# A change to a kernel

A Trainium2 kernel in Tile. Each change is traced through the code before it is run; then its result is given, and at the end why.

## The inputs

From the reference program:

~~~python
D_MODEL = 1024
BATCH = 1
SEQ = 256
DEPTH = 1
DEC_BATCH = 8
DEC_SEQ = 4
PAST_LEN = 2048
PAGE_SIZE = 128
N_META = 16
D_FF = 2816
CONV_A_WIDTH = 3
D_CONV_A = D_MODEL
SSM_EXPAND = 2
D_SSM = SSM_EXPAND * D_MODEL
SSM_HEAD_DIM = 64
SSM_HEADS = D_SSM // SSM_HEAD_DIM
SSM_GROUPS = 4
HEADS_PER_GROUP = SSM_HEADS // SSM_GROUPS
SSM_STATE = 128
SSM_CONV_WIDTH = 4
SSM_CHUNK = 128
D_XBC = D_SSM + 2 * SSM_GROUPS * SSM_STATE
PROJ_SPLITS = (D_CONV_A, D_CONV_A, D_CONV_A, D_SSM, D_XBC, SSM_HEADS, D_MODEL, D_MODEL)
D_IN_PROJ = 3 * D_CONV_A + D_SSM + D_XBC + SSM_HEADS + 2 * D_MODEL
EPS = 1e-6
kernel_name = "hybrid_shortconv_ssd_macaron_step"
_first_inputs = setup_inputs
_narrow_inputs = setup_inputs
~~~

The reference program's inputs, by name, type and shape:

~~~text
x_prompt: float32 [1, 256, 1024]
x_sample: float32 [8, 4, 1024]
state_conv_a: float32 [1, 8, 2, 1024]
state_ssm_conv: float32 [1, 8, 3, 3072]
state_ssm: float32 [1, 8, 32, 64, 128]
meta_tokens: float32 [16, 1024]
norm_ffn1: float32 [1, 1024]
ffn1_w_gu: float32 [1, 1024, 5632]
ffn1_w_down: float32 [1, 2816, 1024]
norm_mix: float32 [1, 1024]
w_in: float32 [1, 1024, 10272]
conv_a_w: float32 [1, 3, 1024]
w_a_out: float32 [1, 1024, 1024]
ssm_conv_w: float32 [1, 4, 3072]
ssm_conv_b: float32 [1, 3072]
dt_bias: float32 [1, 32]
a_log: float32 [1, 32]
d_skip: float32 [1, 32]
ssm_norm_w: float32 [1, 2048]
w_b_out: float32 [1, 2048, 1024]
w_o: float32 [1, 1024, 1024]
norm_ffn2: float32 [1, 1024]
ffn2_w_gu: float32 [1, 1024, 5632]
ffn2_w_down: float32 [1, 2816, 1024]
norm_final: float32 [1024]
~~~

## The kernel

This version passes the check below. Parts that the changes do not touch are left out, as marked.

~~~python
from contextlib import ExitStack
import numpy as np
import concourse.bass as bass
import concourse.tile as tile
from concourse import mybir
from concourse._compat import with_exitstack
F32 = mybir.dt.float32
F32R = mybir.dt.float32r
AF = mybir.ActivationFunctionType
ALU = mybir.AluOpType
P = 128
D = 1024
DC = D // P
FF = 2816
FC = FF // P
NM = 16
NP = 256
NB = 8
NT = 4
S0 = NM + NP
T = S0 + NB * NT
TM = T - NM
H = 32
HD = 64
G = 4
XC = 16
XBC = XC + 2 * G
EPS = 1e-6
UT = 8
V_N1, V_NM, V_N2, V_NF = 0, 8, 16, 24
V_CW = 32
V_CB = V_CW + 4 * XBC
V_AW = V_CB + XBC
V_DS = V_AW + 3 * DC
V_SN = V_DS + XC
# ... lines 36 to 38 left out
C_ID, C_TRI, C_GT, C_ONE, C_GTM, C_ONEM, C_GTS, C_TRIS, C_BM, C_MC = (
    0, 128, 256, 384, 512, 640, 768, 896, 928, 936)
NCONST = 938
def program():
# ... lines 43 to 59 left out
    run([("x", order[0]), ("x", order[1])], DC)
    for m in order[2:]:
        run([("x", m)], DC)
    run([("dt", 0)], DC)
    for m in range(XC):
        run([("x", m)], DC)
    for m in range(DC):
        for ph in ("ac", "ah", "ab"):
            run([(ph, m)], DC)
    for m in range(DC):
        run([("ga", m)], DC)
        run([("ya", m)], DC)
    for m in range(DC):
        run([("z", 2 * m)], DC)
        run([("z", 2 * m + 1)], DC)
        run([("gb", m)], DC)
    run([("yb", 0), ("yb", 1)], XC)
    for m in range(2, DC):
        run([("yb", m)], XC)
    run([("wo", 0), ("wo", 1)], DC)
    for m in range(2, DC):
        run([("wo", m)], DC)
# ... lines 82 to 84 left out
TILES = [e for e in PROGRAM if e[0] == "mm"]
NU = (len(TILES) + UT - 1) // UT
@with_exitstack
def tile_step(ctx: ExitStack, tc: tile.TileContext, wst: bass.AP, xT: bass.AP, vec: bass.AP,
              con: bass.AP, hist: bass.AP, hista: bass.AP, h0t: bass.AP, h0n: bass.AP,
              o_y: bass.AP, o_ca: bass.AP, o_cs: bass.AP, o_hp: bass.AP, o_hs: bass.AP):
    nc = tc.nc
    ctx.enter_context(tc.manual_schedule())
    te, act, dve, pool = nc.tensor, nc.scalar, nc.vector, nc.gpsimd
# ... lines 94 to 100 stand in the diff
        return st, st.enter_context(tc.tile_pool(name=name, bufs=1, side=side, reuse_waits="tile"))
    h_st, hp = opened("right", "hp1")
    h = hp.tile([P, DC, T], F32, name="h")
# ... lines 104 to 115 stand in the diff
        return V[:, c:c + 1]
# ... lines 117 to 127 stand in the diff
        while state["split"] < min(NU, upto):
            u = state["split"]
            w_dma(u + 1)
# ... lines 131 to 138 stand in the diff
    side = []
    clock = {"t": 0, "i": 0}
    def after(n, fn):
        due.append((clock["t"] + n, fn))
    def run_due(force=False):
        while True:
            ready = [d for d in due if force or d[0] <= clock["t"]]
            if not ready:
                return
            d = min(ready, key=lambda q: q[0])
            due.remove(d)
            d[1]()
    def side_step():
        while side:
            gen = side.pop(0)
            try:
                next(gen)
                side.append(gen)
# ... lines 157 to 167 left out
    def drive(ph_stop=None, m_stop=None):
        i = clock["i"]
        while i < len(PROGRAM):
# ... lines 171 to 173 left out
            if e[0] == "mm":
                _, ph, m, k, first, last = e
                t = clock["t"]
                u, s = divmod(t, UT)
                if s == 0:
                    w_dma(u + LD)
                    w_split(u + LS)
                c0, c1 = spans[ph]
                if first:
                    ps_t[ph, m] = psm.tile([P, 512], F32, name=f"ps_{ph}{m}", tag="m")
                o = ps_t[ph, m][:, :c1 - c0]
# ... lines 185 to 187 left out
                te.matmul(o, lhsT=wh, rhs=xh, start=first, stop=False)
                te.matmul(o, lhsT=wh, rhs=xl, start=False, stop=False)
                te.matmul(o, lhsT=wl, rhs=xh, start=False, stop=last)
                clock["t"] = t + 1
                run_due()
                if wanted["every"] and clock["t"] % wanted["every"] == 0:
                    side_step()
            else:
                _, ph, m = e
                c0, c1 = spans[ph]
# ... lines 198 to 217 stand in the diff
                                 op0=ALU.mult, op1=ALU.subtract)
    class Norm:
        def __init__(self, name, v0, c0, pl, split=True):
            self.name, self.v, self.c0, self.n, self.pl = name, v0, c0, T - c0, pl
            self.split = split
            self.r = rr[:, :self.n]
            self.acc = pl.tile([P, self.n], F32, name=name + "_acc", tag="nacc")
            if split:
                self.raw = [pl.tile([P, DC, self.n], F32R, name=name + q, tag="nraw" + q) for q in "hl"]
        def chunk(self, k):
# ... lines 228 to 250 stand in the diff
            return [q[:, k, c0:] for q in un]
    def ffn(i, norm, fp, hook):
        c0, n, nraw = norm.c0, norm.n, 2
        spans.update({"g" + i: (c0, T), "u" + i: (c0, T), "d" + i: (c0, T)})
        hh = fp.tile([P, FC, n], F32R, name="hh" + i)
        hl = fp.tile([P, FC, n], F32R, name="hl" + i)
        sg = {}
        def ev_g(j, ps):
            s = fp.tile([P, n], F32, name=f"sg{i}_{j}", tag="sg", bufs=2)
            if j < nraw:
                q = fp.tile([P, n], F32, name=f"sgr{i}_{j}", tag="hid", bufs=2)
                dve.tensor_tensor(out=q, in0=ps, in1=norm.r, op=ALU.mult)
                act.activation(s, q, AF.Silu)
            else:
                act.activation(s, ps, AF.Silu)
            sg[j] = s
        def ev_u(j, ps):
            s = sg.pop(j)
            q = fp.tile([P, n], F32, name=f"hid{i}_{j}", tag="hid", bufs=2)
            dve.tensor_tensor(out=q, in0=ps, in1=s, op=ALU.mult)
            if j < nraw:
                dve.tensor_tensor(out=q, in0=q, in1=norm.r, op=ALU.mult)
            act.activation(hh[:, j, :], q, AF.Copy)
            dve.tensor_tensor(out=hl[:, j, :], in0=q, in1=hh[:, j, :].bitcast(F32), op=ALU.subtract)
        def ev_d(m, ps):
            dve.scalar_tensor_tensor(out=h[:, m, c0:], in0=ps, scalar=0.5, in1=h[:, m, c0:],
                                     op0=ALU.mult, op1=ALU.add)
            hook(m)
# ... lines 279 to 292 stand in the diff
    drive("x")
    f_st.close()
    mix_st, mp = opened("left", "mix")
# ... lines 296 to 302 stand in the diff
    ocs = xp.tile([P, XBC, NB + 1, 3], F32, name="ocs")
    oca = mp.tile([P, DC, NB + 1, 2], F32, name="oca")
    pool.dma_start(hs_t, hist)
    pool.dma_start(ha_t, hista)
    for t in cb:
        pool.memset(t[:, 0:3], 0.0)
    ya = [mp.tile([P, DC, TM], F32R, name="ya" + q) for q in "hl"]
    yas = mp.tile([P, DC, TM], F32, name="yas")
    nraw = 4
    xorder = [e[2] for e in PROGRAM if e[0] == "ev" and e[1] == "x"]
    xpos = {m: i for i, m in enumerate(xorder)}
    CW = 3 + S0 + NB * 7
    CN = CW - 3
    AW = 2 + NP + NB * 6
    AN = AW - 2
    def blocks(t, a, w):
        return t[:, a:a + NB * w].rearrange("p (b w) -> p b w", w=w)
    def tails(t, a, w, keep):
# ... lines 321 to 327 stand in the diff
            dve.tensor_tensor(out=sb[:, :, 3:7], in0=blocks(ps, S0, NT), in1=blocks(nmx.r, S0, NT),
                              op=ALU.mult)
        else:
            act.activation(b[:, 3:3 + S0], ps[:, 0:S0], AF.Copy)
# ... lines 332 to 346 stand in the diff
        act.activation(t, ps, AF.Copy)
        acs[m] = t
    def ev_ah(m, ps):
        b = ab[m % 2]
        t = acs.pop(m)
        sb = blocks(b, 2 + NP, 6)
        pool.tensor_copy(sb[:, :, 0:2], ha_t[:, m])
        dve.tensor_tensor(out=b[:, 0:2 + NP], in0=ps[:, 0:2 + NP], in1=t[:, 0:2 + NP], op=ALU.mult)
        dve.tensor_tensor(out=sb[:, :, 2:6], in0=blocks(ps, 2 + NP, NT), in1=blocks(t, 2 + NP, NT), op=ALU.mult)
        pool.tensor_copy(oca[:, m], tails(b, NP, 6, 2))
        c = mp.tile([P, AW], F32, name=f"cva{m}", tag="cv", bufs=2)
        w = [vcol(V_AW + 3 * m + q) for q in range(3)]
        dve.tensor_scalar(out=c[:, :AN], in0=b[:, 0:AN], scalar1=w[0], scalar2=None, op0=ALU.mult)
        for q in range(1, 3):
            dve.scalar_tensor_tensor(out=c[:, :AN], in0=b[:, q:q + AN], scalar=w[q], in1=c[:, :AN],
                                     op0=ALU.mult, op1=ALU.add)
        acs[m] = c
    def ev_ab(m, ps):
        c = acs.pop(m)
        t = mp.tile([P, TM], F32, name=f"yat{m}", tag="act", bufs=2)
        dve.tensor_tensor(out=t[:, 0:NP], in0=ps[:, 0:NP], in1=c[:, 0:NP], op=ALU.mult)
        dve.tensor_tensor(out=blocks(t, NP, NT), in0=blocks(ps, NP, NT),
                          in1=blocks(c, 2 + NP, 6)[:, :, 0:NT], op=ALU.mult)
        act.activation(ya[0][:, m, :], t, AF.Copy)
        dve.tensor_tensor(out=ya[1][:, m, :], in0=t, in1=ya[0][:, m, :].bitcast(F32), op=ALU.subtract)
    gt = {}
    def ev_gate(pl, key):
        def ev(m, ps):
            t = pl.tile([P, TM], F32, name=f"{key}{m}", tag="act" if key == "ga" else "gb", bufs=2 if key == "ga" else DC)
            act.activation(t, ps, AF.Tanh, scale=0.5)
            gt[key, m] = t
        return ev
    def ev_ya(m, ps):
        dve.scalar_tensor_tensor(out=yas[:, m, :], in0=gt.pop(("ga", m)), scalar=1.0, in1=ps,
                                 op0=ALU.add, op1=ALU.mult)
    dt_box = {}
    handlers.update({"x": ev_x, "ac": ev_ac, "ah": ev_ah, "ab": ev_ab, "ga": ev_gate(mp, "ga"), "ya": ev_ya})
    handlers["dt"] = lambda m, ps: dt_box["fn"](ps)
    spans.update({"x": (0, T), "dt": (0, T), "ac": (NM - 2, T), "ah": (NM - 2, T), "ab": (NM, T),
                  "ga": (NM, T), "ya": (NM, T), "z": (NM, T), "gb": (NM, T), "yb": (NM, T), "wo": (NM, T)})
# ... lines 387 to 391 left out
    drive("x", xorder[nraw])
    run_due(True)
    hd = dram.tile([P, DC, T], F32, name="hd")
    pool.dma_start(hd, h)
    raw_st.close()
    h_st.close()
# ... lines 398 to 403 stand in the diff
    side += [ssd.prompt(), ssd.sample()]
    wanted["every"] = 2
    drive("z")
    wanted["every"] = 0
    flush_side()
    pool.dma_start(o_ca, oca)
    ssd_st.close()
    h_st, hp = opened("right", "hp2")
    h = hp.tile([P, DC, T], F32, name="h2")
    pool.dma_start(h, hd)
    yn_st, yp = opened("right", "yn")
# ... lines 415 to 421 stand in the diff
        q = yp.tile([P, TM], F32, name=f"ysq{m}", tag="ysq", bufs=4)
        act.activation(q, y, AF.Square)
        g, j = divmod(m, XC // G)
        if j == 0:
            gsq[g] = q
        elif j < 3:
            pool.tensor_tensor(out=gsq[g], in0=gsq[g], in1=q, op=ALU.add)
# ... lines 429 to 442 stand in the diff
    handlers.update({"z": ev_z, "gb": ev_gate(yp, "gb"), "yb": ev_yb})
    operands["yb"] = lambda m, k: (yn[0][:, k, :], yn[1][:, k, :])
    operands["wo"] = operands["ya"]
    drive("wo")
    run_due(True)
    yn_st.close()
    raw_st, rawp = opened("right", "raw2")
    n2 = Norm("n2", V_N2, NM, rawp)
    def ev_wo(m, ps):
        dve.tensor_tensor(out=h[:, m, NM:], in0=ps, in1=h[:, m, NM:], op=ALU.add)
        n2.chunk(m)
    handlers["wo"] = ev_wo
    drive("g2")
    n2.begin(6)
    mix_st.close()
    f_st, fp = opened("left", "f2")
# ... lines 459 to 465 stand in the diff
                                 op0=ALU.mult, op1=ALU.mult)
        nc.sync.dma_start(o_y[:, m, :], o)
    f_st.close()
    raw_st.close()
    h_st.close()
class Scan:
    def __init__(self, tc, pss, dram, xs, V, K, h0t, h0n, o_hp, o_hs):
        self.nc, self.pss, self.dram = tc.nc, pss, dram
        self.xs, self.V, self.K = xs, V, K
        self.h0t, self.h0n, self.o_hp, self.o_hs = h0t, h0n, o_hp, o_hs
        self.n = 0
    def ps(self, tag="s", bufs=None):
        self.n += 1
        return self.pss.tile([P, 512], F32, name=f"sps{self.n}", tag=tag, bufs=bufs)
    def t(self, name, shape, bufs=1, dt=F32, tag=None):
        self.n += 1
        return self.sp.tile(shape, dt, name=f"{name}_{self.n}", tag=tag or name, bufs=bufs)
    def steps(self, psd, xp, mp):
        nc, V, K = self.nc, self.V, self.K
        te, act, dve, pool = nc.tensor, nc.scalar, nc.vector, nc.gpsimd
        x, e, s, q = (xp.tile([P, T], F32, name="dt" + i) for i in "xesq")
        st = mp.tile([P, T], F32, name="dtst")
        an = mp.tile([P, 1], F32, name="an")
        dve.tensor_scalar(out=x, in0=psd, scalar1=V[:, V_DTB:V_DTB + 1], scalar2=None, op0=ALU.add)
        dve.scalar_tensor_tensor(out=e, in0=x, scalar=-1.0, in1=x, op0=ALU.mult, op1=ALU.min)
        act.activation(e, e, AF.Exp)
        act.activation(an, V[:, V_AL:V_AL + 1], AF.Exp)
        dve.tensor_scalar(out=s, in0=e, scalar1=2.0, scalar2=None, op0=ALU.add)
        dve.reciprocal(q, s)
# ... lines 495 to 497 left out
        for c in (13, 11, 9, 7, 5, 3):
            dve.scalar_tensor_tensor(out=q, in0=q, scalar=1.0 / c, in1=e, op0=ALU.add, op1=ALU.mult)
# ... lines 500 to 505 left out
    def setup(self):
        nc, K = self.nc, self.K
        te, act, dve, pool = nc.tensor, nc.scalar, nc.vector, nc.gpsimd
        st = self.st
        ident = K[:, C_ID:C_ID + P]
# ... lines 511 to 514 left out
        for i in range(4):
            src = st[:, i * P - (P - NM) * (i > 0):][:, :P] if i < 3 else rep
            te.transpose(p[:, i * P:(i + 1) * P], src, ident)
        self.dt = dt = self.t("dtt", [P, 4, H])
        self.da = da = self.t("dta", [P, 4, H])
        pv = p.rearrange("p (i c) -> p i c", i=4)
        dve.tensor_copy(dt, pv[:, :, 0:H])
        act.activation(da, pv[:, :, 64:64 + H], AF.Copy)
        yield
        p = self.ps()
        pv = p[:, 0:7 * H].rearrange("p (i c) -> p i c", c=H)
        te.matmul(pv[:, 0], lhsT=K[:, C_GTM:C_GTM + P], rhs=da[:, 0], start=True, stop=True)
        te.matmul(pv[:, 1], lhsT=K[:, C_GT:C_GT + P], rhs=da[:, 1], start=True, stop=True)
        te.matmul(pv[:, 2], lhsT=K[:, C_GT:C_GT + P], rhs=da[:, 2], start=True, stop=True)
        te.matmul(pv[:, 3], lhsT=K[0:32, C_GTS:C_GTS + P], rhs=da[0:32, 3], start=True, stop=True)
        te.matmul(pv[:, 4], lhsT=K[:, C_ONEM:C_ONEM + P], rhs=da[:, 0], start=True, stop=True)
        te.matmul(pv[:, 5], lhsT=K[:, C_ONE:C_ONE + P], rhs=da[:, 1], start=True, stop=True)
        te.matmul(pv[:, 6], lhsT=K[:, C_ONE:C_ONE + P], rhs=da[:, 2], start=True, stop=True)
        er = self.t("er", [P, 7, H])
        act.activation(er, pv, AF.Exp)
        self.etot = er[:, 4:7]
        self.dtr = self.t("dtr", [P, 4, H])
        dve.tensor_tensor(out=self.dtr, in0=dt, in1=er[:, 0:4], op=ALU.mult)
        dve.tensor_scalar(out=self.dtr[:, 0], in0=self.dtr[:, 0], scalar1=K[:, C_MC:C_MC + 1],
                          scalar2=None, op0=ALU.mult)
        yield
        p = self.ps()
        self.cum = self.t("cum", [P, 3, H])
        for i in (1, 2):
            te.matmul(p[:, i * H:(i + 1) * H], lhsT=K[:, C_TRI:C_TRI + P], rhs=da[:, i], start=True, stop=True)
        te.matmul(p[0:32, 3 * H:4 * H], lhsT=K[0:32, C_TRIS:C_TRIS + 32], rhs=da[0:32, 3], start=True, stop=True)
        for i in (1, 2):
            te.matmul(p[0:32, P * i:P * (i + 1)], lhsT=da[:, i], rhs=K[:, C_TRI:C_TRI + P], start=True, stop=True)
        te.matmul(p[0:32, 3 * P:3 * P + 32], lhsT=da[0:32, 3], rhs=K[0:32, C_TRIS:C_TRIS + 32],
# ... lines 549 to 554 stand in the diff
        self.cds = self.dram.tile([H, 32], F32, name="cumds")
        pool.dma_start(self.cd, ct[:, 0:2 * P])
        pool.dma_start(self.cds, ct[:, 2 * P:])
        yield
    def prompt(self):
        nc, K, V, xs = self.nc, self.K, self.V, self.xs
        te, act, dve, pool = nc.tensor, nc.scalar, nc.vector, nc.gpsimd
# ... lines 562 to 598 stand in the diff
                    te.transpose(p[:, (2 * (i - 1) + j) * P:(2 * (i - 1) + j + 1) * P],
                                 xs[:, 2 * hg + j, seg0[i]:seg0[i] + P], ident)
            pv = p.rearrange("p (c h d) -> p c h d", c=2, h=4)
            dve.tensor_tensor(out=xd, in0=pv, op=ALU.mult,
                              in1=self.dt[:, 1:3, hs].unsqueeze(3).to_broadcast([P, 2, 4, HD]))
            dve.tensor_tensor(out=xr[:, 1:3], in0=pv, op=ALU.mult,
                              in1=self.dtr[:, 1:3, hs].unsqueeze(3).to_broadcast([P, 2, 4, HD]))
            yield
            p = self.ps()
            for j in range(2):
                te.transpose(p[:, j * P:(j + 1) * P], xs[:, 2 * hg + j, 0:P], ident)
# ... lines 610 to 628 stand in the diff
                o = p[:, i * 2 * P:(i + 1) * 2 * P] if i < 2 else p2[:, 0:2 * P]
                te.matmul(o, lhsT=bt[:, i], rhs=xr[:, i].rearrange("p h d -> p (h d)"), start=True, stop=True)
            act.activation(hm, p[:, 0:2 * P].rearrange("p (h d) -> p h d", h=4), AF.Copy)
            prev = hm
            for i, o in ((1, h1), (2, hf)):
                src = p[:, 2 * P:] if i == 1 else p2[:, 0:2 * P]
                dve.tensor_tensor(out=o, in0=prev, op=ALU.mult,
                                  in1=self.etot[:, i, hs].unsqueeze(2).to_broadcast([P, 4, HD]))
# ... lines 637 to 662 stand in the diff
            dve.tensor_tensor(out=t1, in0=py.rearrange("p (j t) -> p j t", j=2), in1=t1, op=ALU.add)
            for j in range(2):
                y = xs[:, 2 * hg + j, NM:S0]
                m = V_DS + 2 * hg + j
# ... lines 667 to 672 stand in the diff
        te, act, dve, pool = nc.tensor, nc.scalar, nc.vector, nc.gpsimd
        ident = K[:, C_ID:C_ID + P]
        NS = NB * NT
        while not self.ready:
            yield
        hts, hns = {}, {}
        def load(c):
            if c < XC:
                hts[c] = self.t("h0t", [P, NB, P], bufs=2)
                pool.dma_start(hts[c], self.h0t[c])
                hns[c] = self.t("h0n", [P, NB, P], bufs=2)
                pool.dma_start(hns[c], self.h0n[c])
        acb = self.t("acbs", [NS, H, NS], tag="h0o", bufs=2)
        pool.dma_start(acb, self.cds.partition_broadcast(NS))
        p = self.ps()
        for g in range(G):
            te.matmul(p[0:NS, g * NS:(g + 1) * NS], lhsT=xs[:, XC + g, S0:T], rhs=xs[:, XC + G + g, S0:T],
                      start=True, stop=True)
        cbs = self.t("cbs", [NS, G, NS])
        tri = K[0:NS, C_TRIS:C_TRIS + NS].unsqueeze(1).to_broadcast([NS, G, NS])
        dve.tensor_tensor(out=cbs, in0=p[0:NS, 0:G * NS].rearrange("p (g t) -> p g t", g=G), in1=tri, op=ALU.mult)
        yield
        load(0)
        dve.tensor_tensor(out=acb, in0=acb, in1=self.cum[0:NS, 2].unsqueeze(2).to_broadcast([NS, H, NS]),
                          op=ALU.subtract)
        dve.tensor_scalar(out=acb, in0=acb, scalar1=0.0, scalar2=None, op0=ALU.min)
        act.activation(acb, acb, AF.Exp)
        yield
        for g in range(G):
            a = acb[:, 8 * g:8 * g + 8]
            dve.tensor_tensor(out=a, in0=a, in1=cbs[:, g].unsqueeze(1).to_broadcast([NS, 8, NS]), op=ALU.mult)
        load(1)
        yield
        def four(c0):
            r = self.t("rep", [P, 4, 4, NS], bufs=2, tag="tmp")
            src = xs[:, c0:c0 + 4, S0:T].unsqueeze(2).to_broadcast([P, 4, 4, NS])
# ... lines 709 to 711 left out
        rep = four(XC)
        for g in range(G):
            te.transpose(p[:, g * P:(g + 1) * P], rep[:, g], ident)
        bs = self.t("bs", [P, G, P], dt=F32R)
        pv = p.rearrange("p (g n) -> p g n", g=G)
        act.activation(bs, pv, AF.Copy)
        for a in (32, 96):
# ... lines 719 to 725 stand in the diff
            rep = four(4 * g)
            for j in range(4):
                te.transpose(p[:, j * P:(j + 1) * P], rep[:, j], ident)
            pv = p.rearrange("p (h d) -> p h d", h=8)
            hs = slice(8 * g, 8 * g + 8)
            xt = self.t("xdts", [NS, 8, HD], tag="xdts")
            dve.tensor_tensor(out=xt, in0=pv[0:NS], op=ALU.mult,
                              in1=self.dt[0:NS, 3, hs].unsqueeze(2).to_broadcast([NS, 8, HD]))
            xr = self.t("xrs", [P, 8, HD], bufs=2, tag="tmp")
            dve.tensor_tensor(out=xr, in0=pv, op=ALU.mult,
                              in1=self.dtr[:, 3, hs].unsqueeze(2).to_broadcast([P, 8, HD]))
            xf = xr.rearrange("p h d -> p (h d)")
# ... lines 738 to 750 stand in the diff
            dve.tensor_copy(lt, self.da[0:NS, 3, 8 * g:8 * g + 8].unsqueeze(2).to_broadcast([NS, 8, HD]))
            for j in range(4):
                c = 4 * g + j
                te.matmul(p[:, c * NS:(c + 1) * NS], lhsT=lt[:, 2 * j:2 * j + 2].rearrange("p h d -> p (h d)"),
                          rhs=K[0:NS, C_TRIS:C_TRIS + NS], start=True, stop=True)
# ... lines 756 to 762 stand in the diff
                bm = self.t("bm", [P, NB, P], dt=F32R)
                dve.tensor_tensor(out=bm, in0=bs[:, g].bitcast(F32).unsqueeze(1).to_broadcast([P, NB, P]),
# ... lines 765 to 773 stand in the diff
                te.matmul(p, lhsT=xst[:, g, (c % 4) * P:(c % 4 + 1) * P],
                          rhs=bm[:, 4 * q:4 * q + 4].rearrange("p b n -> p (b n)"), start=True, stop=True)
                for i in range(4):
                    b = 4 * q + i
                    dve.scalar_tensor_tensor(out=ho[:, b], in0=hn[:, b],
                                             scalar=ec[:, c, NT * b + NT - 1:NT * b + NT],
                                             in1=p[:, i * P:(i + 1) * P], op0=ALU.mult, op1=ALU.add)
                yield
# ... lines 782 to 792 stand in the diff
    from concourse.bass_utils import run_bass_kernel_spmd
    a = {k: np.asarray(v) for k, v in inputs.items()}
    f = np.float32
    def chan(v, width=1):
        v = v.reshape(width, -1, P)
        return v.transpose(2, 1, 0).reshape(P, -1)
    w_in = a["w_in"][0]
    o = np.cumsum([0, D, D, D, 2048, 3072, H, D, D])
# ... lines 801 to 806 left out
    wst = np.zeros((NU, P, UT, P), f)
    for t, (_, ph, m, k, _, _) in enumerate(TILES):
        wst[t // UT, :, t % UT] = mats[ph][k * P:(k + 1) * P, m * P:(m + 1) * P]
    x = np.concatenate([a["meta_tokens"], a["x_prompt"][0], a["x_sample"].reshape(NB * NT, D)], 0)
    xT = np.ascontiguousarray(x.reshape(T, DC, P).transpose(2, 1, 0))
    vec = np.concatenate([
        chan(a["norm_ffn1"][0]), chan(a["norm_mix"][0]), chan(a["norm_ffn2"][0]), chan(a["norm_final"]),
        chan(a["ssm_conv_w"][0], 4), chan(a["ssm_conv_b"][0]), chan(a["conv_a_w"][0], 3),
        chan(np.repeat(a["d_skip"][0], HD)), chan(a["ssm_norm_w"][0]),
        np.tile(a["dt_bias"][0], 4)[:, None], np.tile(a["a_log"][0], 4)[:, None]], 1)
    i = np.arange(P)
    con = np.zeros((P, NCONST), f)
    con[:, C_ID:C_ID + P] = np.eye(P)
    con[:, C_TRI:C_TRI + P] = i[:, None] <= i[None, :]
    con[:, C_GT:C_GT + P] = i[:, None] > i[None, :]
    con[:, C_ONE:C_ONE + P] = 1
    con[:, C_GTM:C_GTM + P] = (i[:, None] > i[None, :]) & (i[:, None] < NM)
    con[:, C_ONEM:C_ONEM + P] = i[:, None] < NM
    j = i % 32
    same = i[:32, None] // NT == j[None, :] // NT
# ... lines 827 to 848 left out
    hs = r["o_hs"].transpose(2, 0, 1, 3).reshape(NB, H, HD, P)
# ... lines 850 to 852 left out
~~~

## The check

Each version is built for the chip and then run in the instruction-level simulator with its race detector on. The run must end, and the outputs must be finite and agree with the reference within bounds. A version can fail by a data race, a semaphore race, a deadlock, NaN or inf, wrong values, a read of memory that it has not written, or a refusal by the build. The simulator fills memory that was never written with NaN and refuses most reads of bytes that still belong to an earlier tile. Tile gives a tile its slot at its first write; tiles of one tag take their slots in the order in which the code first writes them, while other ready work may be reordered; a deadlock over slots is found when the kernel is built.

## Change 1, to the kernel above

~~~diff
--- before.py
+++ after.py
@@ -94,7 +94,7 @@
     wp = ctx.enter_context(tc.tile_pool(name="wp", bufs=3, reuse_waits="tile"))
     pp = ctx.enter_context(tc.tile_pool(name="pp", bufs=1, reuse_waits="tile"))
     psm = ctx.enter_context(tc.tile_pool(name="psm", bufs=4, space=bass.MemoryType.PSUM, reuse_waits="tile"))
-    pss = ctx.enter_context(tc.tile_pool(name="pss", bufs=3, space=bass.MemoryType.PSUM, reuse_waits="tile"))
+    pss = ctx.enter_context(tc.tile_pool(name="pss", bufs=4, space=bass.MemoryType.PSUM, reuse_waits="tile"))
     dram = ctx.enter_context(tc.tile_pool(name="dram", bufs=1, space=bass.MemoryType.DRAM))
     def opened(side, name):
         st = ExitStack()
@@ -104,12 +104,10 @@
     V = pp.tile([P, NV], F32, name="V")
     K = pp.tile([P, NCONST], F32, name="K")
     rr = pp.tile([P, T], F32, name="rr")
+    tiny = pp.tile([P, 1], F32, name="tiny")
     un = [pp.tile([P, DC, T], F32R, name=n) for n in ("unh", "unl")]
-    act.dma_start(h[:, 0, :], xT[:, 0, :])
-    act.dma_start(V, vec)
-    for k in range(1, DC):
-        act.dma_start(h[:, k, :], xT[:, k, :])
-    act.dma_start(K, con)
+    nc.sync.dma_start(V, vec)
+    nc.sync.dma_start(h[:, 0, :], xT[:, 0, :])
     ident = K[:, C_ID:C_ID + P]
     ones = K[:, C_ONE:C_ONE + P]
     def vcol(c):
@@ -117,11 +115,14 @@
     RAWB, SPLB, LD, LS = 4, 3, 4, 3
     raw_t, hi_t, lo_t = {}, {}, {}
     state = {"dma": 0, "split": 0}
+    def cuts(u):
+        return ((0, 2 * P), (2 * P, UT * P)) if u == 0 else ((0, UT * P),)
     def w_dma(upto):
         while state["dma"] < min(NU, upto):
             u = state["dma"]
             r = wp.tile([P, UT * P], F32, name=f"wraw{u}", tag="wraw", bufs=RAWB)
-            nc.sync.dma_start(r, wst[u])
+            for a, b in cuts(u):
+                nc.sync.dma_start(r[:, a:b], wst[u][:, a:b])
             raw_t[u] = r
             state["dma"] = u + 1
     def w_split(upto):
@@ -131,8 +132,9 @@
             hi = wp.tile([P, UT * P], F32R, name=f"whi{u}", tag="whi", bufs=SPLB)
             lo = wp.tile([P, UT * P], F32R, name=f"wlo{u}", tag="wlo", bufs=SPLB)
             r = raw_t.pop(u)
-            act.activation(hi, r, AF.Copy)
-            dve.tensor_tensor(out=lo, in0=r, in1=hi.bitcast(F32), op=ALU.subtract)
+            for a, b in cuts(u):
+                act.activation(hi[:, a:b], r[:, a:b], AF.Copy)
+                dve.tensor_tensor(out=lo[:, a:b], in0=r[:, a:b], in1=hi[:, a:b].bitcast(F32), op=ALU.subtract)
             hi_t[u], lo_t[u] = hi, lo
             state["split"] = u + 1
     due = []
@@ -198,20 +200,55 @@
                 handlers[ph](m, ps_t.pop((ph, m))[:, :c1 - c0])
             i += 1
         clock["i"] = i
-    def r_from_squares(name, sqs, count, r, pl):
+    def preload(func):
+        act.activation(tiny, V[:, 0:1], func)
+    def rms_scale(name, sqs, count, r, pl, delay, then=None):
         n = r.shape[-1]
+        starts = (0, P, n - P)
         ps = pss.tile([P, 512], F32, name=name + "_ss", tag="s")
-        for i, s in enumerate(sqs):
-            te.matmul(ps[:, :n], lhsT=ones, rhs=s, start=i == 0, stop=i == len(sqs) - 1)
-        ms = pl.tile([P, n], F32, name=name + "_ms", tag="nms")
-        sr = pl.tile([P, n], F32, name=name + "_sr", tag="nsr")
-        dve.tensor_scalar(out=ms, in0=ps[:, :n], scalar1=1.0 / count, scalar2=EPS,
-                          op0=ALU.mult, op1=ALU.add)
+        for i, a in enumerate(starts):
+            for j, q in enumerate(sqs):
+                te.matmul(ps[:, i:i + 1], lhsT=q[:, a:a + P], rhs=ones[:, 0:1], start=j == 0,
+                          stop=j == len(sqs) - 1)
+        ms, sr, rt = (pl.tile([P, 3], F32, name=f"{name}_{q}", tag="n" + q, bufs=2) for q in ("ms", "sr", "rt"))
+        dg = pl.tile([P, 3, P], F32, name=name + "_dg", tag="ndg")
+        dve.tensor_scalar(out=ms, in0=ps[:, 0:3], scalar1=1.0 / count, scalar2=EPS, op0=ALU.mult, op1=ALU.add)
         act.activation(sr, ms, AF.Sqrt)
-        dve.reciprocal(r, sr)
-        dve.tensor_tensor(out=sr, in0=r, in1=r, op=ALU.mult)
+        preload(AF.Silu)
+        dve.reciprocal(rt, sr)
+        dve.tensor_tensor(out=sr, in0=rt, in1=rt, op=ALU.mult)
         dve.scalar_tensor_tensor(out=sr, in0=sr, scalar=-0.5, in1=ms, op0=ALU.mult, op1=ALU.mult)
-        dve.scalar_tensor_tensor(out=r, in0=sr, scalar=1.5, in1=r, op0=ALU.add, op1=ALU.mult)
+        dve.scalar_tensor_tensor(out=rt, in0=sr, scalar=1.5, in1=rt, op0=ALU.add, op1=ALU.mult)
+        for i in range(3):
+            dve.tensor_scalar(out=dg[:, i], in0=ident, scalar1=rt[:, i:i + 1], scalar2=None, op0=ALU.mult)
+        def spread():
+            pr = pss.tile([P, 512], F32, name=name + "_r", tag="s")
+            for i, a in enumerate(starts):
+                b = max(a, i * P)
+                te.matmul(pr[:, b:a + P], lhsT=ones, rhs=dg[:, i, b - a:], start=True, stop=True)
+            act.activation(r, pr[:, :n], AF.Copy)
+            if then:
+                then()
+        if delay:
+            after(delay, spread)
+        else:
+            spread()
+    def scaled_splits(name, pl, tag, chunks, x, r, hi, lo, w):
+        prev = []
+        def low():
+            for k, t in prev:
+                dve.scalar_tensor_tensor(out=lo(k), in0=t, scalar=w(k), in1=hi(k).bitcast(F32),
+                                         op0=ALU.mult, op1=ALU.subtract)
+            prev.clear()
+        def one(k):
+            t = pl.tile([P, r.shape[-1]], F32, name=f"{name}_t{k}", tag=tag, bufs=3)
+            dve.tensor_tensor(out=t, in0=x(k), in1=r, op=ALU.mult)
+            act.activation(hi(k), t, AF.Copy, scale=w(k))
+            low()
+            prev.append((k, t))
+        for i, k in enumerate(chunks):
+            after(1 + i, lambda k=k: one(k))
+        after(1 + len(chunks), low)
     def split_scaled(hi, lo, x, w):
         act.activation(hi, x, AF.Copy, scale=w)
         dve.scalar_tensor_tensor(out=lo, in0=x, scalar=w, in1=hi.bitcast(F32),
@@ -228,23 +265,20 @@
             hk = h[:, k, self.c0:]
             if self.split:
                 split_scaled(self.raw[0][:, k, :], self.raw[1][:, k, :], hk, vcol(self.v + k))
-            if k == 0:
-                act.activation(self.acc, hk, AF.Square)
-                return
-            self.sq = self.pl.tile([P, self.n], F32, name=f"{self.name}_sq{k}", tag="nsq", bufs=2)
-            act.activation(self.sq, hk, AF.Square)
-            if k < DC - 1:
+            if k == DC - 2:
+                preload(AF.Sqrt)
+            self.sq = self.pl.tile([P, self.n], F32, name=f"{self.name}_sq{k}", tag="nsq", bufs=3)
+            act.activation(self.acc if k == 0 else self.sq, hk, AF.Square)
+            if 0 < k < DC - 1:
                 dve.tensor_tensor(out=self.acc, in0=self.acc, in1=self.sq, op=ALU.add)
-        def finish(self):
-            r_from_squares(self.name, [self.acc, self.sq], D, self.r, self.pl)
+        def finish(self, delay, then=None):
+            rms_scale(self.name, [self.acc, self.sq], D, self.r, self.pl, delay, then)
         def begin(self, delay):
-            def go():
-                self.finish()
-                for k in range(DC):
-                    t = self.pl.tile([P, self.n], F32, name=f"{self.name}_t{k}", tag="nsq", bufs=2)
-                    dve.tensor_tensor(out=t, in0=h[:, k, self.c0:], in1=self.r, op=ALU.mult)
-                    split_scaled(un[0][:, k, self.c0:], un[1][:, k, self.c0:], t, vcol(self.v + k))
-            after(delay, go)
+            def splits():
+                scaled_splits(self.name, self.pl, "nsq", range(DC), lambda k: h[:, k, self.c0:], self.r,
+                              lambda k: un[0][:, k, self.c0:], lambda k: un[1][:, k, self.c0:],
+                              lambda k: vcol(self.v + k))
+            after(delay, lambda: self.finish(8, splits))
         def get(self, raw, k, c0):
             if raw:
                 return [q[:, k, c0 - self.c0:] for q in self.raw]
@@ -279,14 +313,19 @@
         operands["g" + i] = operands["u" + i] = lambda m, k: norm.get(m < nraw, k, c0)
         operands["d" + i] = lambda m, k: (hh[:, k, :], hl[:, k, :])
         handlers["g" + i], handlers["u" + i], handlers["d" + i] = ev_g, ev_u, ev_d
+    w_dma(1)
+    nc.sync.dma_start(h[:, 1:4, :], xT[:, 1:4, :])
+    nc.sync.dma_start(h[:, 4:8, :], xT[:, 4:8, :])
     w_dma(2)
+    nc.sync.dma_start(K, con)
     raw_st, rawp = opened("right", "raw1")
     f_st, fp = opened("left", "f1")
     n1 = Norm("n1", V_N1, 0, rawp)
     nmx = Norm("nm", V_NM, 0, rawp)
+    w_split(1)
     for k in range(DC):
-        if k in (0, 3, 6):
-            w_split(k // 3 + 1)
+        if k == 5:
+            w_split(2)
         n1.chunk(k)
     n1.begin(6)
     ffn("1", n1, fp, nmx.chunk)
@@ -296,7 +335,7 @@
     x_st, xp = opened("left", "xphase")
     nmx.begin(6)
     xs = mp.tile([P, XBC, T], F32, name="xs")
-    cb = [xp.tile([P, 3 + S0 + NB * 7 + 4], F32, name=f"cb{i}") for i in range(2)]
+    cb = [xp.tile([P, 3 + S0 + NB * 7 + 4], F32, name=f"cb{i}") for i in range(3)]
     ab = [mp.tile([P, 2 + NP + NB * 6 + 4], F32, name=f"ab{i}") for i in range(2)]
     hs_t = xp.tile([P, XBC, NB, 3], F32, name="hist")
     ha_t = mp.tile([P, DC, NB, 2], F32, name="hista")
@@ -321,7 +360,7 @@
         return t[:, a:a + (NB + 1) * w].rearrange("p (i w) -> p i w", w=w)[:, :, 0:keep]
     def ev_x(m, ps):
         i = xpos[m]
-        b = cb[i % 2]
+        b = cb[i % 3]
         sb = blocks(b, 3 + S0, 7)
         if i < nraw:
             dve.tensor_tensor(out=b[:, 3:3 + S0], in0=ps[:, 0:S0], in1=nmx.r[:, 0:S0], op=ALU.mult)
@@ -332,15 +371,17 @@
             act.activation(sb[:, :, 3:7], blocks(ps, S0, NT), AF.Copy)
         pool.tensor_copy(sb[:, :, 0:3], hs_t[:, m])
         pool.tensor_copy(ocs[:, m], tails(b, S0, 7, 3))
-        c = mp.tile([P, CW], F32, name=f"cv{m}", tag="cv", bufs=2)
+        c = xp.tile([P, CW], F32, name=f"cv{m}", tag="cv", bufs=3)
         w = [vcol(V_CW + 4 * m + q) for q in range(4)]
         dve.tensor_scalar(out=c[:, :CN], in0=b[:, 0:CN], scalar1=w[0], scalar2=None, op0=ALU.mult)
         for q in range(1, 4):
             dve.scalar_tensor_tensor(out=c[:, :CN], in0=b[:, q:q + CN], scalar=w[q], in1=c[:, :CN],
                                      op0=ALU.mult, op1=ALU.add)
-        bias = vcol(V_CB + m)
-        act.activation(xs[:, m, 0:S0], c[:, 0:S0], AF.Silu, bias=bias)
-        act.activation(blocks(xs[:, m, :], S0, NT), blocks(c, 3 + S0, 7)[:, :, 0:NT], AF.Silu, bias=bias)
+        def last():
+            bias = vcol(V_CB + m)
+            act.activation(xs[:, m, 0:S0], c[:, 0:S0], AF.Silu, bias=bias)
+            act.activation(blocks(xs[:, m, :], S0, NT), blocks(c, 3 + S0, 7)[:, :, 0:NT], AF.Silu, bias=bias)
+        after(6, last)
     acs = {}
     def ev_ac(m, ps):
         t = mp.tile([P, TM + 2], F32, name=f"act{m}", tag="act", bufs=2)
@@ -398,6 +439,7 @@
     ssd = Scan(tc, pss, dram, xs, V, K, h0t, h0n, o_hp, o_hs)
     dt_box["fn"] = lambda ps: ssd.steps(ps, xp, mp)
     drive("ac")
+    run_due(True)
     pool.dma_start(o_cs, ocs)
     x_st.close()
     ssd_st, ssd.sp = opened("right", "ssd")
@@ -415,7 +457,7 @@
     yn = [yp.tile([P, XC, TM], F32R, name="yn" + q) for q in "hl"]
     gsq = {}
     def ev_z(m, ps):
-        s = yp.tile([P, TM], F32, name=f"sz{m}", tag="sz", bufs=2)
+        s = yp.tile([P, TM], F32, name=f"sz{m}", tag="sz", bufs=3)
         act.activation(s, ps, AF.Silu)
         y = xs[:, m, NM:]
         dve.tensor_tensor(out=y, in0=y, in1=s, op=ALU.mult)
@@ -429,14 +471,15 @@
         else:
             def fin():
                 r = yp.tile([P, TM], F32, name=f"gr{g}", tag="gr", bufs=2)
-                r_from_squares(f"g{g}", [gsq[g], q], HD * H // G, r, yp)
-                for mm in range(4 * g, 4 * g + 4):
-                    t = yp.tile([P, TM], F32, name=f"ynt{mm}", tag="sz", bufs=2)
-                    dve.tensor_tensor(out=t, in0=xs[:, mm, NM:], in1=r, op=ALU.mult)
-                    split_scaled(yn[0][:, mm, :], yn[1][:, mm, :], t, vcol(V_SN + mm))
+                def splits():
+                    scaled_splits(f"g{g}", yp, "sz", range(4 * g, 4 * g + 4), lambda k: xs[:, k, NM:], r,
+                                  lambda k: yn[0][:, k, :], lambda k: yn[1][:, k, :],
+                                  lambda k: vcol(V_SN + k))
+                preload(AF.Sqrt)
+                rms_scale(f"g{g}", [gsq[g], q], HD * H // G, r, yp, 8, splits)
             after(6, fin)
     def ev_yb(m, ps):
-        t = yp.tile([P, TM], F32, name=f"mg{m}", tag="sz", bufs=2)
+        t = yp.tile([P, TM], F32, name=f"mg{m}", tag="sz", bufs=3)
         dve.scalar_tensor_tensor(out=t, in0=gt.pop(("gb", m)), scalar=1.0, in1=ps, op0=ALU.add, op1=ALU.mult)
         dve.tensor_tensor(out=t, in0=t, in1=yas[:, m, :], op=ALU.add)
         split_scaled(ya[0][:, m, :], ya[1][:, m, :], t, 0.5)
@@ -459,7 +502,8 @@
     nf = Norm("nf", V_NF, NM, fp, split=False)
     ffn("2", n2, fp, nf.chunk)
     drive()
-    nf.finish()
+    run_due(True)
+    nf.finish(0)
     for m in range(DC):
         o = fp.tile([P, TM], F32, name=f"o{m}", tag="o", bufs=4)
         dve.scalar_tensor_tensor(out=o, in0=h[:, m, NM:], scalar=vcol(V_NF + m), in1=nf.r,
@@ -549,6 +593,8 @@
                   start=True, stop=True)
         dve.tensor_copy(self.cum[:, 0:2], p[:, H:3 * H].rearrange("p (i c) -> p i c", c=H))
         dve.tensor_copy(self.cum[0:32, 2], p[0:32, 3 * H:4 * H])
+        self.ncum = self.t("ncum", [P, 2, H])
+        dve.tensor_scalar(out=self.ncum, in0=self.cum[:, 0:2], scalar1=-1.0, scalar2=None, op0=ALU.mult)
         ct = self.t("cumt", [32, 2 * P + 32])
         act.activation(ct, p[0:32, P:3 * P + 32], AF.Copy)
         self.cd = self.dram.tile([H, 2 * P], F32, name="cumd")
@@ -562,37 +608,34 @@
         ident = K[:, C_ID:C_ID + P]
         yield from self.setup()
         self.ready = True
+        NH = 8
         seg0 = (0, NM, NM + P)
+        box = {}
         def load(hg):
-            a = self.t("acb", [P, 4, 2 * P], bufs=2)
-            pool.dma_start(a, self.cd[4 * hg:4 * hg + 4, :].partition_broadcast(P))
-            return a
-        nxt = load(0)
-        for hg in range(8):
-            g = hg // 2
-            acb = nxt
-            if hg + 1 < 8:
-                nxt = load(hg + 1)
-            if hg % 2 == 0:
-                p = self.ps()
-                for c in range(2):
-                    a = seg0[c + 1]
-                    te.matmul(p[:, c * P:(c + 1) * P], lhsT=xs[:, XC + g, a:a + P],
-                              rhs=xs[:, XC + G + g, a:a + P], start=True, stop=True)
-                cbm = self.t("cbm", [P, 2, P])
-                tri = K[:, C_TRI:C_TRI + P].unsqueeze(1).to_broadcast([P, 2, P])
-                dve.tensor_tensor(out=cbm, in0=p[:, 0:2 * P].rearrange("p (c t) -> p c t", c=2), in1=tri,
-                                  op=ALU.mult)
-                yield
-                p = self.ps()
-                for i in range(3):
-                    te.transpose(p[:, i * P:(i + 1) * P], xs[:, XC + g, seg0[i]:seg0[i] + P], ident)
-                bt = self.t("bt", [P, 3, P])
-                act.activation(bt, p[:, 0:3 * P].rearrange("p (i n) -> p i n", i=3), AF.Copy)
-                yield
+            if hg < NH:
+                box["acb"] = self.t("acb", [P, 4, 2 * P])
+                pool.dma_start(box["acb"], self.cd[4 * hg:4 * hg + 4, :].partition_broadcast(P))
+        def group(g):
+            p = self.ps()
+            for c in range(2):
+                a = seg0[c + 1]
+                te.matmul(p[:, c * P:(c + 1) * P], lhsT=xs[:, XC + g, a:a + P],
+                          rhs=xs[:, XC + G + g, a:a + P], start=True, stop=True)
+            cbm = box["cbm"] = self.t("cbm", [P, 2, P])
+            tri = K[:, C_TRI:C_TRI + P].unsqueeze(1).to_broadcast([P, 2, P])
+            dve.tensor_tensor(out=cbm, in0=p[:, 0:2 * P].rearrange("p (c t) -> p c t", c=2), in1=tri,
+                              op=ALU.mult)
+            yield
+            p = self.ps()
+            for i in range(3):
+                te.transpose(p[:, i * P:(i + 1) * P], xs[:, XC + g, seg0[i]:seg0[i] + P], ident)
+            bt = box["bt"] = self.t("bt", [P, 3, P])
+            act.activation(bt, p[:, 0:3 * P].rearrange("p (i n) -> p i n", i=3), AF.Copy)
+            yield
+        def tokens(hg):
             hs = slice(4 * hg, 4 * hg + 4)
-            xd = self.t("xd", [P, 2, 4, HD])
-            xr = self.t("xr", [P, 3, 4, HD])
+            xd = box["xd", hg] = self.t("xd", [P, 2, 4, HD], bufs=2)
+            xr = box["xr", hg] = self.t("xr", [P, 3, 4, HD])
             p = self.ps()
             for i in (1, 2):
                 for j in range(2):
@@ -610,19 +653,30 @@
             dve.tensor_tensor(out=xr[:, 0], in0=p[:, 0:2 * P].rearrange("p (h d) -> p h d", h=4), op=ALU.mult,
                               in1=self.dtr[:, 0, hs].unsqueeze(2).to_broadcast([P, 4, HD]))
             yield
-            w = self.t("w", [P, 4, 2, P])
+        def weights(hg):
+            acb = box["acb"]
+            w = box["w", hg] = self.t("w", [P, 4, 2, P])
             for j in range(4):
                 for c in range(2):
-                    dve.tensor_scalar(out=w[:, j, c], in0=acb[:, j, c * P:(c + 1) * P],
-                                      scalar1=self.cum[:, c, 4 * hg + j:4 * hg + j + 1], scalar2=0.0,
-                                      op0=ALU.subtract, op1=ALU.min)
+                    act.activation(w[:, j, c], acb[:, j, c * P:(c + 1) * P], AF.Exp,
+                                   bias=self.ncum[:, c, 4 * hg + j:4 * hg + j + 1])
                 if j % 2:
-                    act.activation(w[:, j - 1:j + 1], w[:, j - 1:j + 1], AF.Exp)
                     yield
-            dve.tensor_tensor(out=w, in0=w, in1=cbm.unsqueeze(1).to_broadcast([P, 4, 2, P]), op=ALU.mult)
-            hm = self.t("hm", [P, 4, HD])
-            h1 = self.t("h1", [P, 4, HD])
-            hf = self.t("hf", [P, 4, HD])
+            eb = box["eb", hg] = self.t("eb", [P, 2, 2, P])
+            for half in range(2):
+                a = slice(64 * half, 64 * half + 64)
+                act.activation(eb[a].rearrange("p j c t -> p j (c t)"),
+                               acb[a].rearrange("p (j k) t -> p j k t", k=2)[:, :, half], AF.Exp)
+            wv = w.rearrange("p j c t -> p j (c t)")
+            cb = box["cbm"].rearrange("p c t -> p (c t)").unsqueeze(1).to_broadcast([P, 4, 2 * P])
+            dve.scalar_tensor_tensor(out=wv, in0=wv, scalar=1.0, in1=cb, op0=ALU.min, op1=ALU.mult)
+            load(hg + 1)
+            yield
+        def states(hg):
+            hs = slice(4 * hg, 4 * hg + 4)
+            xr, bt = box.pop(("xr", hg)), box["bt"]
+            hm, h1, hf = (self.t(q, [P, 4, HD]) for q in ("hm", "h1", "hf"))
+            box["h", hg] = hm, h1
             p = self.ps()
             p2 = self.ps()
             for i in range(3):
@@ -637,26 +691,23 @@
                 dve.tensor_tensor(out=o, in0=src.rearrange("p (h d) -> p h d", h=4), in1=o, op=ALU.add)
                 prev = o
             pool.dma_start(self.o_hp[hg], hf.rearrange("p h d -> p (h d)"))
-            eb = self.t("eb", [P, 2, 2, P])
-            for half in range(2):
-                a = slice(64 * half, 64 * half + 64)
-                act.activation(eb[a].rearrange("p j c t -> p j (c t)"),
-                               acb[a].rearrange("p (j k) t -> p j k t", k=2)[:, :, half], AF.Exp)
-            yield
+            yield
+        def outputs(hg):
+            g = hg // 2
+            xd, w, eb, (hm, h1) = (box.pop((q, hg)) for q in ("xd", "w", "eb", "h"))
             py = self.ps()
             po = self.ps()
-            for j in range(2):
-                for c in range(2):
-                    for k in range(2):
-                        te.matmul(py[64 * k:64 * k + 64, (2 * j + c) * P:(2 * j + c + 1) * P],
-                                  lhsT=xd[:, c, 2 * j + k], rhs=w[:, 2 * j + k, c], start=True, stop=True)
             for j in range(2):
                 for c in range(2):
                     src = hm if c == 0 else h1
                     te.matmul(po[:, (2 * j + c) * P:(2 * j + c + 1) * P],
                               lhsT=src[:, 2 * j:2 * j + 2].rearrange("p h d -> p (h d)"),
                               rhs=xs[:, XC + G + g, seg0[c + 1]:seg0[c + 1] + P], start=True, stop=True)
-            yield
+            for j in range(2):
+                for c in range(2):
+                    for k in range(2):
+                        te.matmul(py[64 * k:64 * k + 64, (2 * j + c) * P:(2 * j + c + 1) * P],
+                                  lhsT=xd[:, c, 2 * j + k], rhs=w[:, 2 * j + k, c], start=True, stop=True)
             t1 = self.t("t1", [P, 2, 2 * P], bufs=2, tag="tmp")
             dve.tensor_tensor(out=t1, in0=po.rearrange("p (j t) -> p j t", j=2),
                               in1=eb.rearrange("p j c t -> p j (c t)"), op=ALU.mult)
@@ -667,6 +718,19 @@
                 dve.scalar_tensor_tensor(out=y, in0=y, scalar=V[:, m:m + 1], in1=t1[:, j], op0=ALU.mult,
                                          op1=ALU.add)
             yield
+        load(0)
+        yield from group(0)
+        yield from tokens(0)
+        yield from weights(0)
+        for hg in range(NH):
+            yield from states(hg)
+            if hg + 1 < NH:
+                yield from tokens(hg + 1)
+                if hg % 2:
+                    yield from group((hg + 1) // 2)
+            yield from outputs(hg)
+            if hg + 1 < NH:
+                yield from weights(hg + 1)
     ready = False
     def sample(self):
         nc, K, V, xs = self.nc, self.K, self.V, self.xs
@@ -719,7 +783,6 @@
             dve.tensor_tensor(out=bs[a:a + 32], in0=pv[a:a + 32], in1=bs[a:a + 32].bitcast(F32), op=ALU.subtract)
         yield
         xst = self.t("xst", [P, G, 512], dt=F32R)
-        pd = self.ps()
         ydt = self.t("ydt", [P, XC, NS])
         for g in range(G):
             p = self.ps()
@@ -738,13 +801,14 @@
             act.activation(xst[:, g], xf, AF.Copy)
             dve.tensor_tensor(out=xst[64:P, g], in0=xf[64:P], in1=xst[64:P, g].bitcast(F32), op=ALU.subtract)
             yield
+            pd = self.ps()
             for j in range(8):
                 hh = 8 * g + j
-                c, k = divmod(hh, 2)
+                c, k = divmod(j, 2)
                 te.matmul(pd[64 * k:64 * k + 64, c * NS:(c + 1) * NS], lhsT=xt[:, j], rhs=acb[:, hh],
                           start=True, stop=True)
-            yield
-        act.activation(ydt, pd.rearrange("p (c t) -> p c t", c=XC), AF.Copy)
+            act.activation(ydt[:, 4 * g:4 * g + 4], pd[:, 0:4 * NS].rearrange("p (c t) -> p c t", c=4), AF.Copy)
+            yield
         p = self.ps()
         for g in range(G):
             lt = self.t("dar", [NS, 8, HD], tag="xdts")
@@ -756,7 +820,7 @@
         ec = self.t("ec", [P, XC, NS])
         act.activation(ec, p.rearrange("p (c t) -> p c t", c=XC), AF.Exp)
         yield
-        yo = self.ps(tag="yo", bufs=1)
+        yo = self.t("yo", [P, XC, NS])
         for c in range(XC):
             g = c // 4
             if c % 4 == 0:
@@ -765,9 +829,11 @@
                                   in1=K[:, C_BM:C_BM + NB].unsqueeze(2).to_broadcast([P, NB, P]), op=ALU.mult)
             ht, hn = hts.pop(c), hns.pop(c)
             ho = self.t("h0o", [P, NB, P], bufs=2)
+            p = self.ps()
             for b in range(NB):
-                te.matmul(yo[:, c * NS + NT * b:c * NS + NT * b + NT], lhsT=ht[:, b],
+                te.matmul(p[:, NT * b:NT * b + NT], lhsT=ht[:, b],
                           rhs=xs[:, XC + G + g, S0 + NT * b:S0 + NT * b + NT], start=True, stop=True)
+            dve.tensor_tensor(out=yo[:, c], in0=p[:, 0:NS], in1=ec[:, c], op=ALU.mult)
             yield
             for q in range(2):
                 p = self.ps()
@@ -782,11 +848,10 @@
             pool.dma_start(self.o_hs[c], ho)
             load(c + 2)
         y = xs[:, 0:XC, S0:T]
-        dve.tensor_tensor(out=ec, in0=yo.rearrange("p (c t) -> p c t", c=XC), in1=ec, op=ALU.mult)
-        dve.tensor_tensor(out=ec, in0=ec, in1=ydt, op=ALU.add)
+        dve.tensor_tensor(out=yo, in0=yo, in1=ydt, op=ALU.add)
         yield
         dve.tensor_tensor(out=y, in0=y, in1=V[:, V_DS:V_DS + XC].unsqueeze(2).to_broadcast([P, XC, NS]), op=ALU.mult)
-        dve.tensor_tensor(out=y, in0=y, in1=ec, op=ALU.add)
+        dve.tensor_tensor(out=y, in0=y, in1=yo, op=ALU.add)
         yield
 def kernel(**inputs):
     import concourse.bacc as bacc
~~~

### Trace

1. Hunks in order.
- `pss` bufs 3 to 4 (PSUM); new `tiny`; input DMAs moved to `nc.sync`, `h` in three pieces, `K` later; unit 0 loaded and split in two cuts.
- `r_from_squares` replaced by `rms_scale`, `preload`, `scaled_splits` (tags `s`, `nms`, `nsr`, `nrt`, `ndg`, `nsq`/`sz` at 3).
- `Norm.chunk/finish/begin` deferred through `after`.
- `cb` three buffers; `cv` of `ev_x` moves to `xp`; Silu into `xs` deferred by 6; `run_due(True)` after `drive("ac")` and before `nf.finish(0)`.
- `ev_z`, `ev_yb`: group norm deferred.
- `setup`: `ncum`. `prompt`: split into stages, `acb` bufs 2 to 1, `xd` bufs 2, Exp now taken before the clamp.
- `sample`: `pd` per group, `yo` moved from PSUM to SBUF.

2. PSUM banks. Before: `psm` 4, tag `s` 3, tag `yo` 1, total 8. After: 4 + 4 with `yo` now from `self.t`. Eight banks, the chip's count.

3. Start-up. `w_dma(1)` writes `r[:, 0:256]` and `r[:, 256:1024]`; `w_split(1)` reads the same cuts. `h[:, 0]`, `h[:, 1:4]`, `h[:, 4:8]` cover k = 0..7 and are issued before `n1.chunk`. `K` is issued before `n1.begin(6)`, its first reader. `preload` reads `V[:, 0:1]` after the `V` load and writes `tiny`, which nothing reads. Is Sqrt of `V[:, 0:1]` finite? It is `norm_ffn1`; its values are not printed.

4. `rms_scale` accumulation. Groups i = 0, 1, 2 share one bank at columns 0, 1, 2. Can a later `start` spoil an earlier sum? The Trainium skill, "PSUM — Partial Sum Buffer", states that a first matmul clears written-bits and not data. The loop over j (start, then stop) finishes before the next i starts, so no two groups are open together, and `ms` reads three finished columns.

5. `spread` indices. n = 304: starts (0, 128, 176); i = 2 has b = max(176, 256) = 256, output `pr[:, 256:304]`, rhs `dg[:, 2, 80:]`, width 48. n = 288: starts (0, 128, 160); output 256:288, rhs offset 96, width 32. Column t of `ones.T @ diag(rt)` equals `rt[t]`, and partition 80 of block 2 is token 176 + 80 = 256. Columns 0:n are all written before the copy to `r`.

6. Timing of `r` and `un` in the FFN. `begin(6)` fires at +6, `spread` at +14, `one(0..7)` at +15..+22, the last `low` at +23. `one(k)` writes hi(k) and lo(k−1). The FFN ordering lies in lines 43 to 59, left out. With four raw runs of 8 tiles issued as pairs, the first event falls at +15 and the first `un` read at +32, both later. In the mix phase the printed pair `run([("x", order[0]), ("x", order[1])], DC)` is 16 tiles, so `nmx.r` is first read no earlier than `spread` at +14; `run_due(True)` after `drive("x", xorder[nraw])` flushes the rest. Tag `nsq`: `t_k` is released by `low` inside `one(k+1)`, so two are live against 3 slots. The tile `sq0` is declared and never written, so it takes no slot.

7. Group norm. `z(4g+3)` event at t0; `fin` +6, `spread` +14, splits +15..+18, last `low` +19. For g = 3, `gb7` takes t0..t0+8, then the `yb` pair runs 32 tiles. If interleaved over k, chunk 12 is first read at +8+24 = +32; if `yb0` ran alone first, lo(12), written at +16, is read at +20 and lo(15), written at +19, at +23. Both orders hold. Tag `sz`: one split tile plus `sz{m}` live, three slots.

8. Deferred `last` in `ev_x`. Events are 8 tiles apart, except the first pair; `cv` has 3 slots and each is read 6 tiles on. The final `last` is flushed by `run_due(True)` before `x_st.close()`, so `xp` is still open and `xs` is complete before the scan starts. `cb[i % 3]` each get `memset(t[:, 0:3])` through `for t in cb`.

9. Stage order in `prompt`. Sequence: states(hg), tokens(hg+1), group when hg is odd, outputs(hg), weights(hg+1). `xr` (1 slot) is consumed in states(hg) before tokens(hg+1) writes it. `xd` has hg and hg+1 live, hence 2. For hg = 1, group(1) overwrites `cbm`, last read in weights(1), and `bt`, last read in states(1); weights(2) and states(2) get group 1, as 2 // 2 = 1 requires. `w`, `eb`, `hm`, `h1` are read in outputs(hg) before the next writes. `load(hg + 1)` follows every `acb` read, including `eb`. No `s` tile is held across a `yield` in the printed lines, so four slots cannot cycle.

10. `sample`. j = 0..7 gives c = 0..3, k = 0..1, filling `pd[:, 0:128]` on both halves; chunk 4g + c equals the old hh // 2. Per chunk, `p[:, 4b:4b+4]` for b = 0..7 fills 0:32; `yo[:, c] = p * ec[:, c]`, and `ec` is no longer overwritten, so the `ho` reads stay right.

11. The Exp in `weights`. Old: `min(acb − cum, 0)` then Exp, argument never positive. New: `act.activation(w[:, j, c], acb..., AF.Exp, bias=self.ncum...)`, so `w[s, t] = exp(cum[t] − cum[s])` on all 128 × 128 entries. `ncum` is written in `setup` from `cum[:, 0:2]` before any use. `cum` is a running sum of `da`, and `da` = dt · A is negative, so for t < s the argument is +sum of |da| over up to 127 tokens. fp32 exp overflows above about 88.7, which is an average |da| of 0.70 per token. |A| = exp(`a_log`), dt = softplus(projection + `dt_bias`). The drawing of `a_log` and `dt_bias` is not printed. With |A| near 16 the threshold is dt of 0.044; with |A| near 8 it is 0.087. With 32 heads, two chunks, and projection noise that raises the mean softplus, one head crossing is likely. That entry of `w` in SBUF is then +inf.

12. Does the clamp close it? `op0=ALU.min` with 1.0 maps inf to 1, and `cb` is zero for t < s through `tri`, so 1 × 0 = 0 and the output value matches the old one; exp(min(x, 0)) = min(exp(x), 1). The clamp repairs the final value but comes one instruction after the inf has been written to `w` and is read as an input. `eb` takes Exp of `acb` ≤ 0 and stays finite. The Trainium skill does not say how the simulator treats an inf in an intermediate tile; the check lists NaN or inf met on the way as a failure.

13. Weighing. Banks, indices, slots and deferred writes close at the lines quoted in steps 2 to 10. SBUF growth cannot be totalled, since pool contents are partly left out. The one place that does not close is the unclamped Exp: overflow depends on the inputs and not on the schedule, and is probable at the magnitudes of step 11. A space refusal would come earlier but has no sum behind it. The forecast is an inf in `w` during `weights`, with a pass as the alternative if the decay sums stay under 88.7 or only outputs are tested.

Verdict before the run: it produces NaN or inf (chance of passing: 40 in 100).

### Result

The version produced NaN or inf.

~~~text
NonfiniteError: dt.float32@acb_12_3687_set:[[1024, 128], [1, 128]]_acted has 7410 nonfinite elements, 45.22705078125%
~~~

## Trying a fix

Step 11 found it. `acb_12_3687` is `load`'s `acb` tile: row step 1024 is 4 × 256, and the 128 × 128 slice feeds one `AF.Exp` in `weights`. Its result has 7410 nonfinite elements of 16384. The clamp to zero has to precede the `Exp`.

~~~diff
--- before.py
+++ after.py
@@ -659,7 +659,9 @@
             for j in range(4):
                 for c in range(2):
-                    act.activation(w[:, j, c], acb[:, j, c * P:(c + 1) * P], AF.Exp,
-                                   bias=self.ncum[:, c, 4 * hg + j:4 * hg + j + 1])
+                    dve.tensor_scalar(out=w[:, j, c], in0=acb[:, j, c * P:(c + 1) * P],
+                                      scalar1=self.ncum[:, c, 4 * hg + j:4 * hg + j + 1], scalar2=0.0,
+                                      op0=ALU.add, op1=ALU.min)
                 if j % 2:
+                    act.activation(w[:, j - 1:j + 1], w[:, j - 1:j + 1], AF.Exp)
                     yield
             eb = box["eb", hg] = self.t("eb", [P, 2, 2, P])
~~~

Every argument of the `Exp` into `w` is now at most zero, so no entry can overflow, and the later `ALU.min` with 1.0 is harmless. `ncum` is written in `setup` before use. `eb` and the clamped `acb` in `sample` are bounded as well. No tile or slot is added. The remaining risk is a fault in later code, such as the per-group `pd`, the new `yo` or the deferred group norm, which the stopped run may never have reached. Chance of passing: 88 in 100.

The patched version passed the check.

The run bears out the forecast that the clamp removes the overflow, and no later fault showed; the patched version was not run on a chip. The patch cures the fault. It gives up the subtraction through the activation's bias, which is back on VectorE. The late `op0=ALU.min` is now redundant, and `self.cum` with `ALU.subtract` would serve in the same place without `ncum`.

## Why change 1 failed

The simulator stops at a nonfinite activation result, even where later code would remove it; the message shows this rule. Before the change `op0=ALU.subtract, op1=ALU.min` bounded the argument at zero ahead of the `Exp`.

By the code, min(inf, 1) × 0 = 0, so a chip likely gives correct outputs and only the checker objects (not run).

The trace in hindsight. Step 11 decided it and holds. Step 12's doubt is settled: the simulator rejects an inf in an activation result. The message covers one head and one chunk, and there the overflow was not marginal: the nonfinite entries are about 91% of the 8128 entries with t < s. Step 12 places the late clamp one instruction after the inf; the two `Exp` calls into `eb` and, for most heads, further `Exp` calls into `w` come in between.

Step 7's clock counts hold on a recount: tile j of `yb0`, run alone, is read at clock +8+j and `run_due()` follows it, so lo(12) is read at +20 and lo(15) at +23. Its count of one live split tile under tag `sz` is short by one: `one(k)` writes its tile before `low` reads the previous one, so two are live there, and with one `sz{m}` that makes three, the number of slots. Step 1 is also loose: `Norm.chunk` is not deferred, and `ev_yb` only gets a third buffer.

Step 11 guessed the unprinted `a_log` and `dt_bias` draws and the sign of `da`; step 6 rested on left-out FFN ordering; step 3 left Sqrt of `V[:, 0:1]` open. The patched version keeps the lines of steps 3 and 6 and passes, which settles them in the simulator. Step 12 read "met on the way" into the check, whose text does not say it; only the message shows it.

To carry over. When a change moves a clamp from before an Exp to after it, compute the largest argument over the masked entries too; above about 88.7 fp32 overflows, and the simulator stops at that activation even if a later min and mask would remove the inf.
